# A change to a kernel

A Trainium2 kernel in raw Bass. Each change is traced through the code before it is run; then its result is given, and at the end why.

## The inputs

From the reference program:

~~~python
D_MODEL = 1024
BATCH = 1
SEQ = 2048
DEPTH = 1
GRID_W = 64
CTX_LEN = 256
N_MIXERS = 3
N_ATTN_LAYERS = len(range(0, DEPTH, N_MIXERS))
N_LRU_LAYERS = len(range(1, DEPTH, N_MIXERS))
N_CONV_LAYERS = len(range(2, DEPTH, N_MIXERS))
HEAD_DIM = 64
N_HEADS = D_MODEL // HEAD_DIM
N_KV_HEADS = 4
GROUP = N_HEADS // N_KV_HEADS
WINDOW = 128
BLOCK = 128
ROPE_BASE = 10000.0
D_RNN = D_MODEL
LRU_BLOCK_W = 256
N_LRU_BLOCKS = D_RNN // LRU_BLOCK_W
LRU_CONV_W = 4
LRU_CONV_PAD = (LRU_CONV_W // 2, LRU_CONV_W - 1 - LRU_CONV_W // 2)
LRU_C = 8.0
CONV_K = 31
CONV_PAD = (CONV_K // 2, CONV_K // 2)
N_EXPERTS = 16
D_FF_EXPERT = 2 * D_MODEL
EC_CAPACITY_FACTOR = 2
DEEPNORM_ALPHA = (2 * DEPTH) ** 0.25
DEEPNORM_BETA = (8 * DEPTH) ** -0.25
LN_EPS = 1e-5
NEG_INF = -1e30
kernel_name = "hybrid_interleaved_diffusion_trunk"
~~~

The reference program's inputs, by name, type and shape:

~~~text
x: float32 [1, 2048, 1024]
c: float32 [1, 1024]
ctx: float32 [1, 256, 1024]
c_ctx: float32 [1024]
ada_w: float32 [1, 1024, 6144]
ada_b: float32 [1, 6144]
ln1_g: float32 [1, 1024]
ln1_b: float32 [1, 1024]
ln2_g: float32 [1, 1024]
ln2_b: float32 [1, 1024]
attn_w_qkv: float32 [1, 1024, 1536]
attn_sink: float32 [1, 16]
attn_w_o: float32 [1, 1024, 1024]
lru_w_in: float32 [0, 1024, 2048]
lru_conv_w: float32 [0, 4, 1024]
lru_conv_b: float32 [0, 1024]
lru_gate_a_w: float32 [0, 2, 4, 256, 256]
lru_gate_a_b: float32 [0, 2, 1024]
lru_gate_x_w: float32 [0, 2, 4, 256, 256]
lru_gate_x_b: float32 [0, 2, 1024]
lru_lambda: float32 [0, 2, 1024]
lru_w_out: float32 [0, 1024, 1024]
conv_w_in: float32 [0, 1024, 2048]
conv_b_in: float32 [0, 2048]
conv_dw_w: float32 [0, 31, 1024]
conv_dw_b: float32 [0, 1024]
conv_ln_g: float32 [0, 1024]
conv_ln_b: float32 [0, 1024]
conv_w_out: float32 [0, 1024, 1024]
conv_b_out: float32 [0, 1024]
moe_router: float32 [1, 1024, 16]
moe_w1: float32 [1, 16, 1024, 2048]
moe_w3: float32 [1, 16, 1024, 2048]
moe_w2: float32 [1, 16, 2048, 1024]
~~~

## The kernel

This version passes the check below. Parts that the changes do not touch are left out, as marked.

~~~python
from contextlib import ExitStack
import concourse.bass as bass
from concourse import mybir
F32 = mybir.dt.float32
F32R = mybir.dt.float32r
BF16 = mybir.dt.bfloat16
F16 = mybir.dt.float16
U32 = mybir.dt.uint32
I32 = mybir.dt.int32
ALU = mybir.AluOpType
ACT = mybir.ActivationFunctionType
AX_X = mybir.AxisListType.X
P = 128
BANK = 512
# ... lines 15 to 17 left out
        _, self.T, self.D = x.shape
        self.CTX = ctx.shape[1]
        self.H = attn_sink.shape[1]
        self.DH = self.D // self.H
        self.QKV = attn_w_qkv.shape[2]
        self.G = (self.QKV // self.DH - self.H) // 2
        self.HG = self.H // self.G
        self.E = moe_router.shape[2]
        self.F = moe_w1.shape[3]
        self.CAP = 2 * self.T // self.E
        self.NT = self.T // P
        self.NC = self.CTX // P
        self.KD = self.D // P
        self.MOD = ada_w.shape[2]
        self.WIN = 3 * P
# ... lines 33 to 36 left out
def wait(eng, sem, value):
    if isinstance(value, int) and value <= 0:
        return
    eng.wait_ge(sem, value)
# ... lines 41 to 49 left out
def modulation(nc, d, io, scratch, const, wqkv_hi, wqkv_lo):
    RING = 3
# ... lines 52 to 54 left out
    with ExitStack() as ctx:
        sb = lambda n, s, t=F32: ctx.enter_context(nc.sbuf_tensor(n, s, t))
        sem = lambda n: ctx.enter_context(nc.semaphore(n))
# ... lines 58 to 60 left out
        bias = [sb(f"bias{q}", [2, BANK]) for q in range(RING)]
        mod = [sb(f"mod{q}", [2, BANK]) for q in range(RING)]
        w_raw = sb("w_raw", [P, d.KD, BANK])
        ps = [ctx.enter_context(nc.psum_tensor(f"mod_ps{q}", [P, BANK], F32)) for q in range(RING)]
# ... lines 65 to 129 left out
def projection(nc, d, io, scratch, const, wqkv_hi, wqkv_lo, k_ctx, v_ctx):
# ... lines 131 to 133 left out
    HALF = d.DH // 2
    FILL = 4
    NB = 3
    def fills_before(s):
        return 2 * s if isinstance(s, int) and s <= S0 else 2 * S0 + 6 * (s - S0)
    with ExitStack() as ctx:
        sb = lambda n, s, t=F32: ctx.enter_context(nc.sbuf_tensor(n, s, t))
        psum = lambda n, s: ctx.enter_context(nc.psum_tensor(n, s, F32))
        sem = lambda n: ctx.enter_context(nc.semaphore(n))
        rows = sb("mod_rows", [P, 4, d.D])
        x_in = [sb(f"x_in{b}", [P, d.D]) for b in range(2)]
# ... lines 145 to 158 left out
        ps_t = [psum(f"ps_t{b}", [P, FILL, P]) for b in range(NB)]
        rows_loaded, rows_ready, tables_loaded = sem("rows_loaded"), sem("rows_ready"), sem("tables_loaded")
        x_loaded = [sem(f"x_loaded{b}") for b in range(2)]
# ... lines 162 to 165 left out
        turned, moved = sem("turned"), sem("moved")
# ... lines 167 to 169 left out
        def run(eng, step, ahead=0):
# ... lines 171 to 188 left out
        def _(sp):
# ... lines 190 to 199 left out
            def load(s, b):
                wait(sp, modulated, s - 1)
                src = io["x"][0, bass.ds((s - S0) * P, P), :] if is_latent(s) else io["ctx"][0, s * P:(s + 1) * P, :]
# ... lines 203 to 249 left out
        def _(act):
            def step(s, b):
                if in_range(s):
                    act.wait_ge(x_turned, s + 1)
                    wait(act, projected, s - 1)
                    act.activation(u_hi[b][:], ps_x[:], ACT.Copy).then_inc(u_hi_done, 1)
                t = s - 1
                if in_range(t):
# ... lines 258 to 262 left out
                    else:
                        v_hi = v_ctx[:, t, :, 0:d.DH]
                    act.activation(v_hi, ps_q[:, ROT:d.QKV].rearrange("p (g n) -> p g n", g=d.G),
                                   ACT.Copy).then_inc(v_hi_done, 1)
                t = s - 2
                if in_range(t):
                    if is_latent(t):
                        wait(act, k_stored, 16 * (t - S0))
                        wait(act, q_stored, 16 * (t - S0))
                        act.wait_ge(pads_stored, 64)
                    for f, (is_q, h) in enumerate(fill_plan(t)):
                        bank = ps_t[bank_of(t, f)]
                        act.wait_ge(turned, fills_before(t) + f + 1)
                        if is_q:
                            dst, src = qt_out[:, h:h + FILL, :], bank[:]
# ... lines 278 to 284 stand in the diff
                    wait(act, turned, fills_before(t))
                    if is_latent(t):
                        act.activation(q_split[:, :, 0, :], rot_a[:, 0:d.H, :], ACT.Copy)
                    act.activation(k_split[:, :, 0, :, :], copies(rot_a[:, d.H:HK, :], 2, 2),
                                   ACT.Copy).then_inc(hi_done, 1)
            run(act, step)
        @block.vector
        def _(dve):
            dve.memset(qt_out[:, 0:2 * d.G, :], 0.0).then_inc(zeroed, 1)
            dve.wait_ge(rows_loaded, 64)
            dve.tensor_scalar(rows[:, 0:4:2, :], rows[:, 0:4:2, :], 1.0, None, ALU.add).then_inc(rows_ready, 1)
            dve.wait_ge(tables_loaded, 32)
            def step(s, b):
                if in_range(s):
                    dve.wait_ge(u_hi_done, s + 1)
                    wait(dve, projected, s - 1)
                    dve.tensor_tensor(u_lo[b][:], ps_x[:], u_hi[b][:].bitcast(F32), ALU.subtract).then_inc(u_lo_done, 1)
                t = s - 1
                if in_range(t):
# ... lines 304 to 306 left out
                    heads = ps_q[:, 0:ROT].rearrange("p (h n) -> p h n", n=d.DH)
                    if is_latent(t):
                        wait(dve, added, t)
                        cs = cos[:, bass.ds(t - S0, 1), :].broadcast_to([P, HK, d.DH])
                        dve.tensor_tensor(rot_a[:], heads, cs, ALU.mult)
                        for to, of in ((0, 1), (1, 0)):
                            sn = sin[:, bass.ds(t - S0, 1), to * HALF:(to + 1) * HALF].broadcast_to([P, HK, HALF])
                            last = dve.tensor_tensor(rot_b[:, :, to * HALF:(to + 1) * HALF],
# ... lines 315 to 335 left out
        def _(pe):
            def step(s, b):
                if in_range(s):
                    pe.wait_ge(modulated, s + 1)
                    wait(pe, u_lo_done, s)
                    for k in range(d.KD):
                        last = pe.transpose(ps_x[:, k, :], x_mod[b][:, k * P:(k + 1) * P], const["ident"][:])
                    last.then_inc(x_turned, 1)
                t = s - 1
                if in_range(t):
# ... lines 346 to 350 left out
                    for n in range(0 if is_latent(t) else 2, 3):
                        cols = slice(n * BANK, (n + 1) * BANK)
                        for k in range(d.KD):
                            for i, (u, w) in enumerate(((u_hi, wqkv_hi), (u_hi, wqkv_lo), (u_lo, wqkv_hi))):
                                last = pe.matmul(ps_q[:, cols], u[c][:, k, :], w[:, k, cols],
                                                 start=(k == 0 and i == 0), stop=(k == d.KD - 1 and i == 2))
                    last.then_inc(projected, 1)
                t = s - 2
                if in_range(t):
                    pe.wait_ge(hi_done, t + 1)
                    pe.wait_ge(lo_done, t + 1)
                    for f, (is_q, h) in enumerate(fill_plan(t)):
                        bank = ps_t[bank_of(t, f)]
                        wait(pe, moved, fills_before(t) + f + 1 - NB)
                        for i in range(FILL):
                            src = q_split[:, h + i, :, :] if is_q else k_split[:, h + i // 2, i % 2, :, :]
                            last = pe.transpose(bank[:, i, :], src.rearrange("p a n -> p (a n)").bitcast(F32),
                                                const["ident"][:])
                        last.then_inc(turned, 1)
            run(pe, step)
def attention(nc, d, io, scratch, const, k_ctx, v_ctx, aff):
    SLOT = 2 * BANK
    W0, W1, C1 = BANK - d.WIN, BANK, BANK + d.CTX
# ... lines 374 to 380 stand in the diff
        psum = lambda n, s: ctx.enter_context(nc.psum_tensor(n, s, F32))
        sem = lambda n: ctx.enter_context(nc.semaphore(n))
# ... lines 383 to 393 stand in the diff
        o_sum = sb("o_sum", [P, HP, P])
        o_hi = sb("o_hi", [P, HP, P], F32R)
        o_lo = sb("o_lo", [P, HP, P], F32R)
        z = sb("z", [P, d.D])
        t_out = sb("t_out", [P, d.D])
        r_out = sb("r_out", [P, d.D])
        tt = sb("tt", [P, d.KD, P])
        row_g1 = sb("row_g1", [P, d.D])
        row_tg = sb("row_tg", [P, d.D])
        row_tb = sb("row_tb", [P, d.D])
        row_rg = sb("row_rg", [P, d.D])
        row_rb = sb("row_rb", [P, d.D])
# ... lines 406 to 419 stand in the diff
        minus_half = sb("minus_half", [P, 1])
        rstd = sb("rstd", [P, 1])
        lg_t = sb("lg_t", [d.E, P])
        lg_max = sb("lg_max", [P, 1])
        lg_exp = sb("lg_exp", [P, d.E])
        lg_sum = sb("lg_sum", [P, 1])
        lg_inv = sb("lg_inv", [P, 1])
        ps_s = [psum(f"ps_s{b}", [P, SLOT]) for b in range(2)]
        ps_t = [psum(f"ps_pt{b}", [P, HG, P]) for b in range(2)]
        ps_o = psum("ps_o", [P, HG, P])
        ps_y = psum("ps_y", [P, BANK])
        rows_loaded, rows_mid, rows_ready = sem("rows_loaded"), sem("rows_mid"), sem("rows_ready")
# ... lines 432 to 443 stand in the diff
        mv_done, var_done, rstd_done, n_done = sem("mv_done"), sem("var_done"), sem("rstd_done"), sem("n_done")
        scaled, t_done, r_done = sem("scaled3"), sem("t_done"), sem("r_done")
        t_stored, r_stored, aff_stored = sem("t_stored"), sem("r_stored"), sem("aff_stored")
        tt_turned, tt_moved, lg_summed, lg_moved, lg_turned = (sem("tt_turned"), sem("tt_moved"), sem("lg_summed"),
                                                               sem("lg_moved"), sem("lg_turned"))
# ... lines 449 to 466 stand in the diff
            for row, src in ((row_g1, mod[0:1, 2 * d.D:3 * d.D]), (row_tg, io["ln1_g"]), (row_tb, io["ln1_b"]),
                             (row_rg, mod[0:1, 4 * d.D:5 * d.D]), (row_rb, mod[0:1, 3 * d.D:4 * d.D])):
                sp.dma_start(row[:], src.broadcast_to([P, d.D])).then_inc(rows_loaded, 16)
            sp.dma_start(sink[:], io["attn_sink"].broadcast_to([P, d.H])).then_inc(rows_loaded, 16)
# ... lines 471 to 507 stand in the diff
        @block.gpsimd
        def _(pool):
# ... lines 510 to 515 stand in the diff
            pool.affine_select(out=mask[:, 1, :], in_=mask[:, 1, :], compare_op=ALU.is_ge, fill=NEG, base=0,
                               pattern=[[-1, P]], channel_multiplier=1).then_inc(masks_made, 1)
# ... lines 518 to 542 stand in the diff
                        pool.tensor_tensor(r_out[:], r_out[:], row_rb[:], ALU.add).then_inc(r_done, 1)
            run(pool, body)
        @block.scalar
        def _(act):
            for n in range(4):
                cols = slice(n * BANK // 2, (n + 1) * BANK // 2)
                wait(act, wo_hi_done, n)
                wait(act, wo_lo_done, n)
                act.dma_start(wo_raw[:], io["attn_w_o"][0].rearrange("(k p) n -> p k n", p=P)[:, :, cols]).then_inc(wo_loaded, 16)
                act.wait_ge(wo_loaded, 16 * (n + 1))
                act.activation(wo_hi[:, :, cols], wo_raw[:], ACT.Copy).then_inc(wo_hi_done, 1)
# ... lines 554 to 584 stand in the diff
                        act.activation(o_low[:], ps_o[d.DH:P], ACT.Copy).then_inc(o_copied, 1)
                        if pg == G - 1:
# ... lines 587 to 608 stand in the diff
            dve.wait_ge(rows_mid, 3)
            dve.tensor_tensor(row_tg[:], row_tg[:], row_rg[:], ALU.mult).then_inc(rows_mid, 1)
            dve.tensor_tensor(row_tb[:], row_tb[:], row_rg[:], ALU.mult).then_inc(rows_mid, 1)
            dve.wait_ge(rows_mid, 5)
            dve.tensor_tensor(row_tb[:], row_tb[:], row_rb[:], ALU.add).then_inc(rows_mid, 1)
            dve.wait_ge(rows_mid, 6)
            dve.tensor_copy(row_rg[:], z[:]).then_inc(rows_mid, 1)
            dve.tensor_copy(row_rb[:], t_out[:]).then_inc(rows_mid, 1)
            dve.wait_ge(rows_mid, 8)
            dve.sem_inc(rows_ready, 1)
            for n in range(4):
                cols = slice(n * BANK // 2, (n + 1) * BANK // 2)
                dve.wait_ge(wo_hi_done, n + 1)
                dve.tensor_tensor(wo_lo[:, :, cols], wo_raw[:], wo_hi[:, :, cols].bitcast(F32),
                                  ALU.subtract).then_inc(wo_lo_done, 1)
# ... lines 624 to 650 stand in the diff
                dve.wait_ge(pt_hi_done, m + 1)
                wait(dve, pv_done, m - 1)
                dve.tensor_tensor(pt_lo[b][:], ps_t[b][:], pt_hi[b][:].bitcast(F32), ALU.subtract).then_inc(pt_lo_done, 1)
            def join(i, g):
                m = 4 * i + g
                dve.wait_ge(o_copied, m + 1)
                if g == 0:
                    wait(dve, o_lo_done, i)
                for odd in range(2):
                    last = dve.tensor_tensor(o_sum[odd * d.DH:(odd + 1) * d.DH, 2 * g:2 * g + 2, :],
                                             ps_o[0:d.DH, odd:HG:2, :], o_low[:, odd:HG:2, :], ALU.add)
                last.then_inc(o_added, 1)
                if g == G - 1:
# ... lines 664 to 676 stand in the diff
                                         op0=ALU.mult, op1=ALU.add).then_inc(z_done, 1)
                dve.wait_ge(z_done, n + 1)
                dve.bn_stats(stats[:, half, :], z[:, cols]).then_inc(stats_done, 1)
                if half == 1:
                    dve.wait_ge(stats_done, n + 1)
                    apart(dve, const["carried"])
                    dve.bn_aggr(mean_var[:], stats[:].rearrange("p a b -> p (a b)")).then_inc(mv_done, 1)
                    dve.wait_ge(mv_done, t + 1)
# ... lines 685 to 737 stand in the diff
                b = (KB * g + j) % 2
                if j == 0:
# ... lines 740 to 754 stand in the diff
                pe.matmul(ps_o[:], v, pt_lo[b][:], start=False, stop=(j == KB - 1)).then_inc(pv_done, 1)
            def output(t, half):
                cols = slice(half * BANK, (half + 1) * BANK)
# ... lines 758 to 803 stand in the diff
    NE = d.NT * d.E
    with ExitStack() as ctx:
        sb = lambda n, s, t=F32: ctx.enter_context(nc.sbuf_tensor(n, s, t))
        psum = lambda n, s: ctx.enter_context(nc.psum_tensor(n, s, F32))
        sem = lambda n: ctx.enter_context(nc.semaphore(n))
        ones = sb("ones_bf", [P, P], BF16)
        upto = sb("upto_bf", [P, P], BF16)
        bit = sb("bit", [P, 1], I32)
        best = sb("best", [P, d.E])
        cand = sb("cand", [P, d.E])
        kept = sb("kept", [P, d.E])
        reach = sb("reach", [P, d.NT, d.E], BF16)
        count = sb("count", [P, d.E], BF16)
        above = sb("above", [P, d.NT, d.E], BF16)
        equal = sb("equal", [P, d.NT, d.E], BF16)
        missing = sb("missing", [P, d.E])
        early = sb("early", [P, d.NT, d.E])
        chosen = sb("chosen", [P, d.NT, d.E], BF16)
# ... lines 822 to 824 left out
        tried, compared, counted, summed, judged, raised, halved = (sem("tried"), sem("compared"), sem("counted"),
# ... lines 826 to 883 left out
        def _(pe):
            def rank(of):
                flat = of[:].rearrange("p t e -> p (t e)")
                for back in range(d.NT):
                    last = pe.matmul(ps_r[:, back * d.E:NE], (ones if back else upto)[:], flat[:, 0:NE - back * d.E],
# ... lines 889 to 903 left out
def experts(nc, d, io, scratch, const, slot_of):
    KH = 4
    RAW, RING = 3, 3
# ... lines 907 to 912 left out
    TB = 3
# ... lines 914 to 924 left out
    with ExitStack() as ctx:
        sb = lambda n, s, t=F32: ctx.enter_context(nc.sbuf_tensor(n, s, t))
        psum = lambda n, s: ctx.enter_context(nc.psum_tensor(n, s, F32))
        sem = lambda n: ctx.enter_context(nc.semaphore(n))
# ... lines 929 to 949 left out
        ps_t = [psum(f"ps_et{b}", [P, 2, d.CAP]) for b in range(TB)]
# ... lines 951 to 957 left out
        turned, hi_done, lo_done = sem("e_turned"), sem("e_hi_done"), sem("e_lo_done")
# ... lines 959 to 1127 left out
            def turn(e, f, source):
                n = FILLS * e + f + d.KD // 2
                bank = ps_t[(f + d.KD // 2) % TB]
                wait(pe, lo_done, n - TB + 1)
                for k in range(2):
                    for s in range(NS):
                        last = pe.transpose(bank[:, k, s * P:(s + 1) * P], source(s, k), const["ident"][:])
                return last.then_inc(turned, 1)
# ... lines 1136 to 1185 left out
def final_norm(nc, d, io, scratch, const, out):
    NG = 4
    TG = d.NT // NG
    with ExitStack() as ctx:
        sb = lambda n, s, t=F32: ctx.enter_context(nc.sbuf_tensor(n, s, t))
        sem = lambda n: ctx.enter_context(nc.semaphore(n))
# ... lines 1192 to 1195 left out
        mean_var = [sb(f"mean_var6_{b}", [P, 2]) for b in range(2)]
        var_eps = sb("var_eps6", [P, d.NT])
        rstd = sb("rstd6", [P, d.NT])
        shift = sb("shift6", [P, d.NT])
# ... lines 1200 to 1202 left out
        stats_done, mv_done, var_done, rstd_done, shift_done = (sem("stats_done6"), sem("mv_done6"), sem("var_done6"),
                                                                sem("rstd_done6"), sem("shift_done6"))
        norm_done, gain_done, out_done, stored = sem("norm_done6"), sem("gain_done6"), sem("out_done6"), sem("stored6")
        block = ctx.enter_context(nc.Block())
        def run(eng, step, before=None):
# ... lines 1208 to 1265 left out
def trunk(nc, io, out, stop_after=9):
    d = Dims(*[io[k] for k in ("x", "ctx", "ada_w", "attn_w_qkv", "attn_sink", "moe_router", "moe_w1")])
    scratch = {
        "mod": nc.dram_tensor("mod_scr", (2, d.MOD), F32).ap(),
        "qt": nc.dram_tensor("qt_scr", (d.NT, P, d.H, P), F32).ap(),
        "kt": nc.dram_tensor("kt_scr", (P, d.G, 2, (d.NT + 2) * P), F32).ap(),
        "tok": nc.dram_tensor("tok_scr", (d.T, d.D + d.E), F32).ap(),
        "res": nc.dram_tensor("res_scr", (d.T, d.D), F32).ap(),
# ... lines 1274 to 1276 left out
        sb = lambda n, s, t=F32: ctx.enter_context(nc.sbuf_tensor(n, s, t))
        const = {"ident": sb("ident", [P, P]), "ident_bf": sb("ident_bf", [P, P], BF16),
                 "carried": ctx.enter_context(nc.semaphore("carried"))}
        k_ctx = sb("k_ctx", [P, d.G, 2, d.CTX], F32R)
        v_ctx = sb("v_ctx", [P, d.NC, d.G, 2 * d.DH], F32R)
# ... lines 1282 to 1311 left out
    inv = (np.float32(base) ** (-np.arange(head_dim // 4, dtype=np.float32) / np.float32(head_dim // 4))).astype(np.float32)
# ... lines 1313 to 1325 left out
    io = {name: nc.dram_tensor(f"in_{name}", a.shape, mybir.dt.from_np(a.dtype), kind="ExternalInput").ap()
          for name, a in arrays.items()}
# ... lines 1328 to 1331 left out
~~~

## The check

Each version is built for the chip and then run in the instruction-level simulator with its race detector on. The run must end, and the outputs must be finite and agree with the reference within bounds. A version can fail by a data race, a semaphore race, a deadlock, NaN or inf, wrong values, a read of memory that it has not written, or a refusal by the build. The simulator fills memory that was never written with NaN and refuses most reads of bytes that still belong to an earlier tile.

## Change 1, to the kernel above

~~~diff
--- before.py
+++ after.py
@@ -278,7 +278,7 @@
                         else:
                             src = bank[:].rearrange("p (g s) n -> p g s n", s=2)
                             dst = kt_out[:, h:h + 2] if is_latent(t) else k_ctx[:, h:h + 2, :, t * P:(t + 1) * P]
-                        act.activation(dst, src, ACT.Copy).then_inc(moved, 1)
+                        act.activation(dst, src, ACT.Copy, scale=d.DH ** -0.5 if is_q else 1.0).then_inc(moved, 1)
                 t = s - 1
                 if in_range(t):
                     act.wait_ge(added, t + 1)
@@ -374,7 +374,7 @@
     KEYS = d.WIN + d.CTX
     KB = KEYS // P
     HG, G, NT = d.HG, d.G, d.NT
-    SCALE = d.DH ** -0.5
+    LG = BANK // 2
     HP = d.H // 2
     with ExitStack() as ctx:
         sb = lambda n, s, t=F32: ctx.enter_context(nc.sbuf_tensor(n, s, t))
@@ -383,11 +383,11 @@
         wo_raw = sb("wo_raw", [P, HP, BANK // 2])
         wo_hi = sb("wo_hi", [P, HP, d.D], F32R)
         wo_lo = sb("wo_lo", [P, HP, d.D], F32R)
-        q_in = [sb(f"q_in{g}", [P, HG, P], F32R) for g in range(G)]
-        k_in = [sb(f"k_in{g}", [P, 2, d.WIN], F32R) for g in range(G)]
-        v_in = [sb(f"v_in{g}", [P, 3, 2 * d.DH], F32R) for g in range(G)]
+        q_in = [sb(f"q_in{b}", [P, HG, P], F32R) for b in range(2)]
+        k_in = [sb(f"k_in{b}", [P, 2, d.WIN], F32R) for b in range(2)]
+        v_in = [sb(f"v_in{b}", [P, 3, 2 * d.DH], F32R) for b in range(2)]
         x_in = sb("xa_in", [P, d.D])
-        prob = [sb(f"prob{b}", [P, HG, KEYS]) for b in range(2)]
+        prob = [sb(f"prob{g}", [P, HG, KEYS + 1]) for g in range(G)]
         pt_hi = [sb(f"pt_hi{b}", [P, HG, P], F32R) for b in range(2)]
         pt_lo = [sb(f"pt_lo{b}", [P, HG, P], F32R) for b in range(2)]
         o_low = sb("o_low", [d.DH, HG, P])
@@ -406,14 +406,12 @@
         router = sb("router", [P, d.KD, d.E])
         mask = sb("mask", [P, 3, P], BF16)
         sink = sb("sink", [P, d.H])
-        neg_sink = sb("neg_sink", [P, d.H])
-        neg_max = sb("neg_max", [P, HG])
-        bias = [sb(f"bias_{b}", [P, HG]) for b in range(2)]
-        total = [sb(f"total{b}", [P, HG]) for b in range(2)]
-        sink_in = sb("sink_in", [P, HG])
-        sink_exp = sb("sink_exp", [P, HG])
-        all_sum = sb("all_sum", [P, HG])
-        inv = [sb(f"inv{b}", [P, HG]) for b in range(2)]
+        sink_part = [sb(f"sink_part{n}", [P, d.H], BF16) for n in range(3)]
+        sink_key = sb("sink_key", [P, d.H], BF16)
+        ones = sb("ones3", [P, P], BF16)
+        neg_max = [sb(f"neg_max{b}", [P, HG]) for b in range(2)]
+        total = [sb(f"total{g}", [P, HG]) for g in range(G)]
+        inv = [sb(f"inv{g}", [P, HG]) for g in range(G)]
         stats = sb("stats", [P, 2, 6])
         mean_var = sb("mean_var", [P, 2])
         var_eps = sb("var_eps", [P, 1])
@@ -432,12 +430,11 @@
         masks_made, sink_ready, half_made = sem("masks_made"), sem("sink_ready"), sem("half_made")
         router_loaded = sem("router_loaded")
         wo_loaded, wo_hi_done, wo_lo_done = sem("wo_loaded"), sem("wo_hi_done"), sem("wo_lo_done")
-        qk_loaded = [sem(f"qk_loaded{g}") for g in range(G)]
-        v_loaded = [sem(f"v_loaded{g}") for g in range(G)]
+        qk_loaded = [sem(f"qk_loaded{b}") for b in range(2)]
+        v_loaded = [sem(f"v_loaded{b}") for b in range(2)]
         x_loaded = sem("xa_loaded")
-        scored, maxed, biased, expd = sem("scored"), sem("maxed"), sem("biased"), sem("expd")
-        sink_added, sink_expd, summed, inverted, normed = (sem("sink_added"), sem("sink_expd"), sem("summed"),
-                                                           sem("inverted"), sem("normed"))
+        scored, maxed, expd = sem("scored"), sem("maxed"), sem("expd")
+        inverted, normed = sem("inverted"), sem("normed")
         turned, pt_hi_done, pt_lo_done, pv_done = sem("p_turned"), sem("pt_hi_done"), sem("pt_lo_done"), sem("pv_done")
         o_copied, o_added, o_hi_done, o_lo_done = sem("o_copied"), sem("o_added"), sem("o_hi_done"), sem("o_lo_done")
         y_summed, y_gated, z_done, stats_done = sem("y_summed"), sem("y_gated"), sem("z_done"), sem("stats_done")
@@ -449,18 +446,19 @@
         lg_maxed, lg_expd, lg_inverted, aff_done = sem("lg_maxed"), sem("lg_expd"), sem("lg_inverted"), sem("aff_done")
         block = ctx.enter_context(nc.Block())
         def run(eng, body, ahead=0):
-            for i in range(2):
+            for i in range(3):
                 body(i)
-            with eng.Fori(2, NT - 1) as i:
+            with eng.Fori(3, NT - 1) as i:
                 body(i)
-            for i in range(NT - 1, NT + 2):
+            for i in range(NT - 1, NT + 3):
                 body(i)
         def tile(i):
             return not isinstance(i, int) or 0 <= i < NT
-        def slot(g, h):
-            return (4 * g + h + (2 if g else 0)) % 2
-        def back(i, g):
-            return (i, g - 1) if g else (i - 1, G - 1)
+        ORDER = (("S", 0), ("T", 0), ("S", 1), ("T", 1), ("P", 0), ("T", 2), ("P", 1), ("S", 2), ("T", 3),
+                 ("P", 2), ("T", 4), ("P", 3), ("S", 3), ("P", 4))
+        ORDER_ACT = (("T", 0), ("S", 0), ("T", 1), ("S", 1), ("T", 2), ("T", 3), ("S", 2), ("T", 4), ("S", 3))
+        def shift(i, g, steps):
+            return i + (g + steps) // G, (g + steps) % G
         @block.sync
         def _(sp):
             mod = scratch["mod"]
@@ -471,37 +469,41 @@
             sp.dma_start(router[:], io["moe_router"][0].rearrange("(k p) e -> p k e", p=P)).then_inc(router_loaded, 16)
             def load_qk(i, g):
                 qt = scratch["qt"][bass.ds(i, 1), :, g * HG:(g + 1) * HG, :].rearrange("t p h n -> p (t h) n")
-                sp.dma_start(q_in[g][:].bitcast(F32), qt).then_inc(qk_loaded[g], 16)
-                sp.dma_start(k_in[g][:].bitcast(F32), scratch["kt"][:, g, :, bass.ds(i * P, d.WIN)]).then_inc(qk_loaded[g], 16)
+                sp.dma_start(q_in[g % 2][:].bitcast(F32), qt).then_inc(qk_loaded[g % 2], 16)
+                sp.dma_start(k_in[g % 2][:].bitcast(F32),
+                             scratch["kt"][:, g, :, bass.ds(i * P, d.WIN)]).then_inc(qk_loaded[g % 2], 16)
             def load_v(i, g):
-                sp.dma_start(v_in[g][:].bitcast(F32), scratch["v"][bass.ds(i, 3), :, g, :]
-                             .rearrange("t p n -> p t n")).then_inc(v_loaded[g], 16)
-            for g in range(G):
+                sp.dma_start(v_in[g % 2][:].bitcast(F32), scratch["v"][bass.ds(i, 3), :, g, :]
+                             .rearrange("t p n -> p t n")).then_inc(v_loaded[g % 2], 16)
+            for g in range(2):
                 load_qk(0, g)
                 load_v(0, g)
             def body(i):
                 for g in range(G):
-                    if tile(i + 1) and tile(i):
+                    ni, ng = shift(i, g, 2)
+                    if tile(i) and tile(ni):
                         sp.wait_ge(scored, 16 * i + HG * (g + 1))
-                        load_qk(i + 1, g)
-                    pi, pg = back(i, g)
-                    if tile(pi) and tile(pi + 1):
+                        load_qk(ni, ng)
+                    pi, pg = shift(i, g, -2)
+                    if tile(pi) and tile(i):
                         sp.wait_ge(pv_done, KB * (4 * pi + pg + 1))
-                        load_v(pi + 1, pg)
-                    if g == 1 and tile(i - 2):
-                        t = i - 2
+                        load_v(i, g)
+                    t = i - 1
+                    if g == 1 and tile(t):
+                        wait(sp, z_done, 2 * t)
+                        sp.dma_start(x_in[:], io["x"][0, bass.ds(t * P, P), :]).then_inc(x_loaded, 16)
+                    t = i - 2
+                    if g == 2 and tile(t):
+                        sp.wait_ge(t_done, t + 1)
+                        sp.dma_start(scratch["tok"][bass.ds(t * P, P), 0:d.D], t_out[:]).then_inc(t_stored, 16)
+                    if g == 3 and tile(t):
+                        sp.wait_ge(r_done, t + 1)
+                        sp.dma_start(scratch["res"][bass.ds(t * P, P), :], r_out[:]).then_inc(r_stored, 16)
+                    t = i - 3
+                    if g == 2 and tile(t):
                         sp.wait_ge(aff_done, t + 1)
                         sp.dma_start(scratch["tok"][bass.ds(t * P, P), d.D:d.D + d.E],
                                      aff[:, bass.ds(t, 1), :].rearrange("p t e -> p (t e)")).then_inc(aff_stored, 16)
-                    if g == 0 and tile(i - 2):
-                        t = i - 2
-                        sp.wait_ge(t_done, t + 1)
-                        sp.dma_start(scratch["tok"][bass.ds(t * P, P), 0:d.D], t_out[:]).then_inc(t_stored, 16)
-                        sp.wait_ge(r_done, t + 1)
-                        sp.dma_start(scratch["res"][bass.ds(t * P, P), :], r_out[:]).then_inc(r_stored, 16)
-                    if g == 3 and tile(i):
-                        wait(sp, z_done, 2 * i)
-                        sp.dma_start(x_in[:], io["x"][0, bass.ds(i * P, P), :]).then_inc(x_loaded, 16)
             run(sp, body)
             for s in (t_stored, r_stored, aff_stored):
                 sp.wait_ge(s, 16 * NT)
@@ -510,6 +512,7 @@
             pool.memset(minus_half[:], -0.5).then_inc(half_made, 1)
             pool.memset(mask[:, 0:2, :], 0.0).then_inc(masks_made, 1)
             pool.memset(mask[:, 2, :], NEG).then_inc(masks_made, 1)
+            pool.memset(ones[:], 1.0).then_inc(masks_made, 1)
             pool.wait_ge(masks_made, 1)
             pool.affine_select(out=mask[:, 0, :], in_=mask[:, 0, :], compare_op=ALU.is_ge, fill=NEG, base=0,
                                pattern=[[1, P]], channel_multiplier=-1).then_inc(masks_made, 1)
@@ -518,25 +521,27 @@
             pool.wait_ge(rows_ready, 1)
             def body(i):
                 for g in range(G):
-                    if tile(i):
-                        pool.wait_ge(inverted, 4 * i + g + 1)
+                    pi, pg = shift(i, g, -1)
+                    if tile(pi):
+                        pool.wait_ge(inverted, 4 * pi + pg + 1)
                         apart(pool, const["carried"])
                         for h in range(HG):
-                            last = pool.tensor_scalar(prob[g % 2][:, h, :], prob[g % 2][:, h, :],
-                                                      inv[g % 2][:, h:h + 1], 1.0, ALU.mult, ALU.mult)
+                            last = pool.tensor_scalar(prob[pg][:, h, :], prob[pg][:, h, :],
+                                                      inv[pg][:, h:h + 1], 1.0, ALU.mult, ALU.mult)
                         last.then_inc(normed, 1)
-                    t = i - 1
-                    if tile(t) and g == 2:
+                    t = i - 2
+                    if g == 0 and tile(t):
                         pool.wait_ge(var_done, t + 1)
                         pool.wait_ge(half_made, 1)
                         pool.tensor_tensor(rstd[:], var_eps[:], minus_half[:], ALU.pow).then_inc(rstd_done, 1)
-                    if tile(t) and g == 3:
+                    if g == 1 and tile(t):
                         pool.wait_ge(n_done, t + 1)
                         wait(pool, t_stored, 16 * t)
-                        wait(pool, tt_turned, t)
+                        wait(pool, tt_turned, 2 * t)
                         pool.tensor_tensor(t_out[:], z[:], row_tg[:], ALU.mult).then_inc(scaled, 1)
                         pool.wait_ge(scaled, 2 * t + 1)
                         pool.tensor_tensor(t_out[:], t_out[:], row_tb[:], ALU.add).then_inc(t_done, 1)
+                    if g == 2 and tile(t):
                         wait(pool, r_stored, 16 * t)
                         pool.tensor_tensor(r_out[:], z[:], row_rg[:], ALU.mult).then_inc(scaled, 1)
                         pool.wait_ge(scaled, 2 * t + 2)
@@ -554,31 +559,41 @@
             def exp(i, g, h):
                 n = 16 * i + HG * g + h
                 if h == 0:
-                    wait(act, turned, KB * (4 * i + g - 1))
-                act.wait_ge(biased, n + 1)
-                act.activation(prob[g % 2][:, h, :], ps_s[slot(g, h)][:, W0:C1], ACT.Exp, scale=SCALE,
-                               bias=bias[g % 2][:, h:h + 1], accum_out=total[g % 2][:, h:h + 1]).then_inc(expd, 1)
-                if h == HG - 1:
-                    act.wait_ge(sink_added, 4 * i + g + 1)
-                    act.activation(sink_exp[:], sink_in[:], ACT.Exp).then_inc(sink_expd, 1)
+                    wait(act, turned, KB * (4 * (i - 1) + g + 1))
+                act.wait_ge(maxed, n + 1)
+                act.activation(prob[g][:, h, :], ps_s[h % 2][:, W0:C1 + 1], ACT.Exp,
+                               bias=neg_max[g % 2][:, h:h + 1], accum_out=total[g][:, h:h + 1]).then_inc(expd, 1)
             def part(i, g, j):
                 m = KB * (4 * i + g) + j
                 b = (KB * g + j) % 2
                 act.wait_ge(turned, m + 1)
                 wait(act, pv_done, m - 1)
                 act.activation(pt_hi[b][:], ps_t[b][:], ACT.Copy).then_inc(pt_hi_done, 1)
+            def move_tt(t, half):
+                act.wait_ge(tt_turned, 2 * t + half + 1)
+                if half == 0:
+                    wait(act, lg_summed, t)
+                act.activation(tt[:, 4 * half:4 * half + 4, :], ps_y[:].rearrange("p (k n) -> p k n", n=P),
+                               ACT.Copy).then_inc(tt_moved, 1)
             def body(i):
                 for g in range(G):
-                    pi, pg = back(i, g)
-                    for u in range(3):
-                        if tile(i):
-                            for h in ((0, 1), (2,), (3,))[u]:
-                                exp(i, g, h)
-                        if tile(pi):
-                            part(pi, pg, u)
+                    pi, pg = shift(i, g, -2)
+                    t = i - 3
+                    for what, n in ORDER_ACT:
+                        if tile(t) and g == 0 and (what, n) in (("S", 2), ("S", 3)):
+                            move_tt(t, n - 2)
+                        if tile(t) and g == 1 and (what, n) == ("T", 1):
+                            act.wait_ge(lg_summed, t + 1)
+                            act.activation(lg_t[:], ps_y[0:d.E, 0:P], ACT.Copy).then_inc(lg_moved, 1)
+                        if what == "S" and tile(i):
+                            exp(i, g, n)
+                        if what == "T" and tile(pi):
+                            part(pi, pg, n)
+                    if g == 1 and tile(t):
+                        act.wait_ge(lg_maxed, t + 1)
+                        act.activation(lg_exp[:], ps_y[:, LG:LG + d.E], ACT.Exp, bias=lg_max[:],
+                                       accum_out=lg_sum[:]).then_inc(lg_expd, 1)
                     if tile(pi):
-                        for j in range(3, KB):
-                            part(pi, pg, j)
                         m = 4 * pi + pg
                         act.wait_ge(pv_done, KB * (m + 1))
                         wait(act, o_added, m)
@@ -587,22 +602,18 @@
                             act.wait_ge(o_added, m + 1)
                             wait(act, y_summed, 2 * pi)
                             act.activation(o_hi[:], o_sum[:], ACT.Copy).then_inc(o_hi_done, 1)
-                    t = i - 2
-                    if g == 0 and tile(t):
-                        act.wait_ge(tt_turned, t + 1)
-                        wait(act, lg_summed, t)
-                        act.activation(tt[:], ps_s[0][:].rearrange("p (k n) -> p k n", n=P), ACT.Copy).then_inc(tt_moved, 1)
-                        act.wait_ge(lg_summed, t + 1)
-                        act.activation(lg_t[:], ps_s[1][0:d.E, 0:P], ACT.Copy).then_inc(lg_moved, 1)
-                        act.wait_ge(lg_maxed, t + 1)
-                        act.activation(lg_exp[:], ps_s[1][:, BANK:BANK + d.E], ACT.Exp, bias=lg_max[:],
-                                       accum_out=lg_sum[:]).then_inc(lg_expd, 1)
             run(act, body)
         @block.vector
         def _(dve):
             dve.wait_ge(rows_loaded, 96)
-            dve.tensor_scalar(neg_sink[:], sink[:], -1.0, None, ALU.mult).then_inc(sink_ready, 1)
-            dve.wait_ge(sink_ready, 1)
+            dve.memset(sink_key[:], 0.0).then_inc(sink_ready, 1)
+            for n in range(3):
+                dve.tensor_copy(sink_part[n][:], sink[:]).then_inc(sink_ready, 1)
+                dve.wait_ge(sink_ready, 3 * n + 2 if n else 2)
+                dve.tensor_copy(sink_key[32 * n:32 * n + 1, :], sink_part[n][32 * n:32 * n + 1, :]).then_inc(sink_ready, 1)
+                if n < 2:
+                    dve.tensor_tensor(sink[:], sink[:], sink_part[n][:], ALU.subtract).then_inc(sink_ready, 1)
+                    dve.wait_ge(sink_ready, 3 * n + 4)
             dve.tensor_scalar(row_rg[:], row_rg[:], 1.0, None, ALU.add).then_inc(rows_mid, 1)
             dve.tensor_scalar(z[:], row_tg[:], d.alpha, None, ALU.mult).then_inc(rows_mid, 1)
             dve.tensor_scalar(t_out[:], row_tb[:], d.alpha, None, ALU.mult).then_inc(rows_mid, 1)
@@ -624,27 +635,15 @@
             def score_max(i, g, h):
                 n = 16 * i + HG * g + h
                 dve.wait_ge(scored, n + 1)
-                dve.tensor_reduce(neg_max[:, h:h + 1], ps_s[slot(g, h)][:, W0:C1], AX_X, ALU.max,
-                                  negate=True).then_inc(maxed, 1)
-                dve.wait_ge(maxed, n + 1)
                 if h == 0:
                     wait(dve, expd, HG * (4 * i + g - 1))
-                dve.tensor_scalar(bias[g % 2][:, h:h + 1], neg_max[:, h:h + 1], SCALE,
-                                  neg_sink[:, HG * g + h:HG * g + h + 1], ALU.mult, ALU.min).then_inc(biased, 1)
-                if h == HG - 1:
-                    m = 4 * i + g
-                    dve.wait_ge(biased, n + 1)
-                    wait(dve, sink_expd, m)
-                    dve.tensor_tensor(sink_in[:], bias[g % 2][:], neg_sink[:, HG * g:HG * (g + 1)],
-                                      ALU.subtract).then_inc(sink_added, 1)
+                dve.tensor_reduce(neg_max[g % 2][:, h:h + 1], ps_s[h % 2][:, W0:C1 + 1], AX_X, ALU.max,
+                                  negate=True).then_inc(maxed, 1)
             def invert(i, g):
                 m = 4 * i + g
                 dve.wait_ge(expd, HG * (m + 1))
-                dve.wait_ge(sink_expd, m + 1)
-                dve.tensor_tensor(all_sum[:], total[g % 2][:], sink_exp[:], ALU.add).then_inc(summed, 1)
-                dve.wait_ge(summed, m + 1)
-                wait(dve, normed, m - 1)
-                dve.reciprocal(inv[g % 2][:], all_sum[:]).then_inc(inverted, 1)
+                wait(dve, normed, m - 3)
+                dve.reciprocal(inv[g][:], total[g][:]).then_inc(inverted, 1)
             def part(i, g, j):
                 m = KB * (4 * i + g) + j
                 b = (KB * g + j) % 2
@@ -664,13 +663,16 @@
                     dve.wait_ge(o_hi_done, i + 1)
                     wait(dve, y_summed, 2 * i)
                     dve.tensor_tensor(o_lo[:], o_sum[:], o_hi[:].bitcast(F32), ALU.subtract).then_inc(o_lo_done, 1)
-            def layer_norm_in(t, half):
+            def gate_in(t, half):
                 n = 2 * t + half
                 cols = slice(half * BANK, (half + 1) * BANK)
                 dve.wait_ge(y_summed, n + 1)
                 if half == 0:
                     wait(dve, r_done, t)
                 dve.tensor_tensor(z[:, cols], ps_y[:], row_g1[:, cols], ALU.mult).then_inc(y_gated, 1)
+            def add_in(t, half):
+                n = 2 * t + half
+                cols = slice(half * BANK, (half + 1) * BANK)
                 dve.wait_ge(y_gated, n + 1)
                 dve.wait_ge(x_loaded, 16 * (t + 1))
                 dve.scalar_tensor_tensor(out=z[:, cols], in0=x_in[:, cols], scalar=d.alpha, in1=z[:, cols],
@@ -685,53 +687,57 @@
                     dve.tensor_scalar(var_eps[:], mean_var[:, 1:2], d.eps, None, ALU.add).then_inc(var_done, 1)
             def body(i):
                 for g in range(G):
-                    pi, pg = back(i, g)
-                    for u in range(3):
-                        if tile(i):
-                            for h in ((0, 1), (2,), (3,))[u]:
-                                score_max(i, g, h)
-                        if tile(pi):
-                            part(pi, pg, u)
+                    pi, pg = shift(i, g, -2)
+                    for what, n in ORDER:
+                        if what == "S" and tile(i):
+                            score_max(i, g, n)
+                        if what == "T" and tile(pi):
+                            part(pi, pg, n)
+                        if (what, n) in (("T", 1), ("T", 4)):
+                            add_or_gate = gate_in if n == 1 else add_in
+                            if g == 3 and tile(i - 1):
+                                add_or_gate(i - 1, 0)
+                            if g == 0 and tile(i - 2):
+                                add_or_gate(i - 2, 1)
+                    t = i - 3
+                    if g == 1 and tile(t):
+                        dve.wait_ge(lg_turned, t + 1)
+                        dve.tensor_reduce(lg_max[:], ps_y[:, LG:LG + d.E], AX_X, ALU.max, negate=True).then_inc(lg_maxed, 1)
                     if tile(i):
                         invert(i, g)
-                    if g == 3 and tile(i - 1):
-                        dve.wait_ge(rstd_done, i)
-                        dve.tensor_scalar(z[:], z[:], mean_var[:, 0:1], rstd[:], ALU.subtract, ALU.mult).then_inc(n_done, 1)
                     if tile(pi):
-                        for j in range(3, KB):
-                            part(pi, pg, j)
                         join(pi, pg)
-                    t = i - 2
-                    if g == 0 and tile(t):
-                        dve.wait_ge(lg_turned, t + 1)
-                        dve.tensor_reduce(lg_max[:], ps_s[1][:, BANK:BANK + d.E], AX_X, ALU.max, negate=True).then_inc(lg_maxed, 1)
+                    if g == 1 and tile(t):
                         dve.wait_ge(lg_expd, t + 1)
                         dve.reciprocal(lg_inv[:], lg_sum[:]).then_inc(lg_inverted, 1)
                         dve.wait_ge(lg_inverted, t + 1)
                         dve.tensor_scalar(aff[:, bass.ds(t, 1), :].rearrange("p t e -> p (t e)"), lg_exp[:], lg_inv[:],
                                           None, ALU.mult).then_inc(aff_done, 1)
-                    if g in (1, 2) and tile(i - 1):
-                        layer_norm_in(i - 1, g - 1)
+                    t = i - 2
+                    if g == 0 and tile(t):
+                        dve.wait_ge(rstd_done, t + 1)
+                        dve.tensor_scalar(z[:], z[:], mean_var[:, 0:1], rstd[:], ALU.subtract, ALU.mult).then_inc(n_done, 1)
             run(dve, body)
         @block.tensor
         def _(pe):
-            pe.wait_ge(masks_made, 4)
+            pe.wait_ge(masks_made, 5)
+            pe.wait_ge(sink_ready, 9)
             def scores(i, g, h):
                 n = 16 * i + HG * g + h
-                s = ps_s[slot(g, h)]
+                s, q, k = ps_s[h % 2], q_in[g % 2], k_in[g % 2]
                 if h == 0:
-                    pe.wait_ge(qk_loaded[g], 32 * (i + 1))
+                    pe.wait_ge(qk_loaded[g % 2], 32 * (2 * i + g // 2 + 1))
                 wait(pe, expd, n - 1)
-                if g == 1 and h < 2 and tile(i - 2):
-                    pe.wait_ge(tt_moved if h == 0 else lg_expd, i - 1)
                 for part in range(2):
-                    pe.matmul(s[:, W0:W1], q_in[g][:, h, :], k_in[g][:, part, :], start=(part == 0), stop=False)
+                    pe.matmul(s[:, W0:W1], q[:, h, :], k[:, part, :], start=(part == 0), stop=False)
                 left = 2 if isinstance(i, int) and i == 0 else 0
                 right = 2 if isinstance(i, int) and i == NT - 1 else 1
                 pe.matmul(s[:, W0:W0 + P], const["ident_bf"][:], mask[:, left, :], start=False, stop=False)
                 pe.matmul(s[:, W1 - P:W1], const["ident_bf"][:], mask[:, right, :], start=False, stop=True)
                 for part in range(2):
-                    last = pe.matmul(s[:, W1:C1], q_in[g][:, h, :], k_ctx[:, g, part, :], start=(part == 0), stop=(part == 1))
+                    pe.matmul(s[:, W1:C1], q[:, h, :], k_ctx[:, g, part, :], start=(part == 0), stop=(part == 1))
+                column = HG * g + h
+                last = pe.matmul(s[:, C1:C1 + 1], ones[:], sink_key[:, column:column + 1], start=True, stop=True)
                 last.then_inc(scored, 1)
             def turn(i, g, j):
                 m = KB * (4 * i + g) + j
@@ -740,15 +746,15 @@
                     pe.wait_ge(normed, 4 * i + g + 1)
                 wait(pe, pt_lo_done, m - 1)
                 for h in range(HG):
-                    last = pe.transpose(ps_t[b][:, h, :], prob[g % 2][:, h, j * P:(j + 1) * P], const["ident"][:])
+                    last = pe.transpose(ps_t[b][:, h, :], prob[g][:, h, j * P:(j + 1) * P], const["ident"][:])
                 last.then_inc(turned, 1)
             def product(i, g, j):
                 m = KB * (4 * i + g) + j
                 b = (KB * g + j) % 2
                 if j == 0:
-                    pe.wait_ge(v_loaded[g], 16 * (i + 1))
+                    pe.wait_ge(v_loaded[g % 2], 16 * (2 * i + g // 2 + 1))
                     wait(pe, o_added, 4 * i + g)
-                v = v_in[g][:, j, :] if j < 3 else v_ctx[:, j - 3, g, :]
+                v = v_in[g % 2][:, j, :] if j < 3 else v_ctx[:, j - 3, g, :]
                 pe.wait_ge(pt_hi_done, m + 1)
                 pe.matmul(ps_o[:], v, pt_hi[b][:], start=(j == 0), stop=False)
                 pe.wait_ge(pt_lo_done, m + 1)
@@ -758,46 +764,51 @@
                 if half == 0:
                     pe.wait_ge(o_lo_done, t + 1)
                     pe.wait_ge(wo_lo_done, 4)
+                    wait(pe, lg_expd, t - 1)
                 wait(pe, y_gated, 2 * t + half)
                 for k in range(HP):
                     for n, (o, w) in enumerate(((o_hi, wo_hi), (o_hi, wo_lo), (o_lo, wo_hi))):
                         last = pe.matmul(ps_y[:], o[:, k, :], w[:, k, cols], start=(k == 0 and n == 0),
                                          stop=(k == HP - 1 and n == 2))
                 last.then_inc(y_summed, 1)
-            def route(t):
-                pe.wait_ge(t_done, t + 1)
+            def turn_tokens(t, half):
+                if half == 0:
+                    pe.wait_ge(t_done, t + 1)
+                    pe.wait_ge(y_gated, min(2 * t + 4, 2 * NT) if isinstance(t, int) else 2 * t + 4)
+                wait(pe, tt_moved, 2 * t + half)
+                for k in range(4):
+                    cols = slice((4 * half + k) * P, (4 * half + k + 1) * P)
+                    last = pe.transpose(ps_y[:, k * P:(k + 1) * P], t_out[:, cols], const["ident"][:])
+                last.then_inc(tt_turned, 1)
+            def logits(t):
+                pe.wait_ge(tt_moved, 2 * t + 2)
                 pe.wait_ge(router_loaded, 16)
-                pe.wait_ge(expd, 16 * (t + 2) + 4) if tile(t + 2) else pe.wait_ge(expd, 16 * NT)
                 for k in range(d.KD):
-                    last = pe.transpose(ps_s[0][:, k * P:(k + 1) * P], t_out[:, k * P:(k + 1) * P], const["ident"][:])
-                last.then_inc(tt_turned, 1)
-                pe.wait_ge(tt_moved, t + 1)
-                for k in range(d.KD):
-                    last = pe.matmul(ps_s[1][0:d.E, 0:P], router[:, k, :], tt[:, k, :], start=(k == 0), stop=(k == d.KD - 1))
+                    last = pe.matmul(ps_y[0:d.E, 0:P], router[:, k, :], tt[:, k, :], start=(k == 0), stop=(k == d.KD - 1))
                 last.then_inc(lg_summed, 1)
+            def turn_logits(t):
                 pe.wait_ge(lg_moved, t + 1)
                 apart(pe, const["carried"])
-                pe.transpose(ps_s[1][:, BANK:BANK + d.E], lg_t[:], const["ident"][0:d.E, 0:d.E]).then_inc(lg_turned, 1)
+                pe.transpose(ps_y[:, LG:LG + d.E], lg_t[:], const["ident"][0:d.E, 0:d.E]).then_inc(lg_turned, 1)
             def body(i):
                 for g in range(G):
-                    pi, pg = back(i, g)
-                    for u in range(3):
-                        if tile(i):
-                            for h in ((0, 1), (2,), (3,))[u]:
-                                scores(i, g, h)
-                        if tile(pi):
-                            turn(pi, pg, u)
-                            if u:
-                                product(pi, pg, u - 1)
-                    if tile(pi):
-                        for j in range(3, KB + 1):
-                            if j < KB:
-                                turn(pi, pg, j)
-                            product(pi, pg, j - 1)
-                    if g == 0 and tile(i - 2):
-                        route(i - 2)
-                    if g in (1, 2) and tile(i - 1):
-                        output(i - 1, g - 1)
+                    pi, pg = shift(i, g, -2)
+                    t = i - 3
+                    for what, n in ORDER:
+                        if tile(t) and g == 0 and (what, n) in (("S", 2), ("S", 3)):
+                            turn_tokens(t, n - 2)
+                        if tile(t) and g == 1 and (what, n) == ("T", 1):
+                            logits(t)
+                        if tile(t) and g == 1 and (what, n) == ("S", 2):
+                            turn_logits(t)
+                        if what == "S" and tile(i):
+                            scores(i, g, n)
+                        if what == "T" and tile(pi):
+                            turn(pi, pg, n)
+                        if what == "P" and tile(pi):
+                            product(pi, pg, n)
+                    if g in (2, 3) and tile(i - 1):
+                        output(i - 1, g - 2)
             run(pe, body)
 def choice(nc, d, const, aff, slot_of):
     NB = 30
~~~

### Trace

1. Hunks in order.
- Projection copy: ACT.Copy of q gains scale d.DH ** -0.5 (`qt_out`).
- SCALE is removed; LG = BANK // 2 = 256.
- q_in, k_in and v_in go from 4 to 2 buffers. prob goes from 2 to 4, each with KEYS + 1 = 641 columns.
- `sink_part`, `sink_key`, `ones` and `neg_max[2]` arrive, with total and inv at 4 each. bias, sink_in, sink_exp and all_sum go.
- Load semaphores go by parity; biased, sink_added, sink_expd and summed go.
- `run` peels 0..2, loops 3..14 and peels 15..18. `ORDER`, `ORDER_ACT` and `shift` replace slot and back.
- SP: loads run two groups ahead, and x and the stores move.
- Pool: normalises group m-1, with tile work at g 0, 1, 2 for i-2.
- ACT, DVE, PE: products lag two groups, the output is for i-1, and routing for i-3 moves from ps_s to `ps_y`.

2. Sink setup. Do the counts fit? Memset 1, part0 2, wait 2, key row 0 3, subtract 4, wait 4; part1 5, wait 5, row 32 6, subtract 7, wait 7; part2 8, wait 8, row 64 9. PE waits 9. The memset fills all 128 partitions, so `ones` times `sink_key` sums three bf16 pieces to the sink. `ones` is the fifth masks_made increment, and PE waits 5. Both operands are bf16 in SBUF, with one column out.

3. Values. C1 = 768 lies in the slot's second bank; start=True there clears bits, not data, by the Trainium skill's PSUM page, and the group on W1:C1 is closed by then. The read 128..768 is 641 columns, all written. exp gets bias -max with the sink inside both max and sum; the q scale of 0.125 is exact. The mask is now unscaled; NEG's definition is left out, but the mask was multiplied by 0.125 before and is now larger in effect.

4. Space in bytes, printed tensors: wo 73728; q/k/v 13312; x_in 4096; prob 4*10256 = 41024; pt 8192; o_low 2048; o_sum, o_hi, o_lo 12288; z, t_out, r_out 12288; tt 4096; rows 20480; router and mask 1280. That is 192832. The identities and context keys and values add 13056, aff 1024 if it is [P, NT, E] in fp32, and small tensors about 1300: near 208200. Against about 208 KiB (about 212,800 bytes) it fits unless lines left out hold over about 4.6 KB more; slot_of's size is not printed. PSUM: 4+2+1+1 = 8 banks.

5. Group buffers, group m = 4i+g. Loads: PE waits `32 * (2 * i + g // 2 + 1)`; for (1,2) that is 128, the fourth load pair on parity 0. The load for m+2 follows `scored` of m, which needed load m in full, so increments do not mix. v for m is issued after pv_done 5(m-1), and the last reader of that buffer was group m-2. prob[g]: exp waits turned 5(m-3), so group m-4 is turned. inv waits normed m-3. neg_max waits expd 4(m-1), so group m-2 is read. ps_s[h%2]: PE waits expd n-1, so user n-2 is finished, and exp n-2 followed its maxed.

6. Does one slot deadlock? PE: S0 T0 S1 T1 P0 T2 P1 S2 T3 P2 T4 P3 S3 P4. ACT T0 needs PE T0; ACT S0 needs DVE S0. T2 on ACT and DVE needs P0, which needs lo of T0 only. ACT T3 precedes S2; PE T3 needs lo T1 and, through S2, expd of S0. ACT T4 follows S2, whose max DVE takes before T3. PE S3 needs exp S1, P4 needs lo T4. The end copy waits pv_done 5(m+1), the join follows. No cycle.

7. Tile chain at body i. output(i-1,0) at g=2 needs o_lo from slot (i,1). gate_in(i-1,0) at (i,3) needs r_done i-1, made by Pool at (i,2). gate_in(i-2,1) and add_in at (i,0) give var_done; rstd and n_done follow in the same slot. Pool writes t_out at g=1 after tt_turned 2t, met by PE at (i,0). First trip i=2 has t=0, so those waits vanish. x for i-1 waits z_done 2(i-1), met at (i,0). This moves.

8. `ps_y` now has many users. At body i: turn_tokens(i-3,0) at g=0 waits y_gated 2t+4, so gate_in(i-2,1) has read. Half 1 waits tt_moved 2t+1; logits waits 2t+2; turn_logits waits lg_moved. DVE then reads `ps_y[:, LG:LG + d.E]` for lg_max, and ACT reads it for lg_exp. Which PE wait covers those two reads?

9. `wait(pe, lg_expd, t - 1)` in output does. Middle trip i=8: logits of tile 5 are read in (8,1); output(7,0) waits lg_expd 6, covering tile 5. turn_tokens(6,0) in body 9 follows it in PE order.

10. Last trips. Body 16: output(15,0) waits lg_expd 14, tiles 0..13. Body 17 routes tile 14, but `tile(i - 1)` is tile(16), false, so no output runs and nothing on PE waits for lg_expd 15. Body 18: turn_tokens(15,0) waits t_done 16, y_gated min(34, 32) = 32, and tt_moved 30.

11. Might one of these imply the reads indirectly? y_gated 32 comes from slot (17,0), before DVE's reduce in (17,1). tt_moved 30 is move_tt(14,1), also (17,0), before ACT's lg_exp. t_done 16 needs n_done 16, which DVE issues at the end of (17,0), plus t_stored 240 and tt_turned 30, all earlier. Pool's normed work has ended by then. None follows lg_maxed 15 or lg_expd 15. The transposes write columns 0..511 of the bank, including 256..271, so after lg_turned 15 the DVE and ACT reads are unordered against PE's write. The body of `apart` is left out; it is called before turn_logits, so it cannot wait for a read of that result.

12. Does half 1 matter? It waits tt_moved 31, after lg_exp in ACT order, so it is covered; half 0 is not. Pool's two 1024-wide passes may delay t_done past the reads in time, but timing is no ordering.

13. Weighing: group buffers, counts and sink arithmetic close. The open place is the `ps_y` write by turn_tokens(15,0) against the lg_max and lg_exp reads of tile 14, with no wait between, on a shared bank. The forecast is a data race reported near the attention tail; the remaining doubt is whether the detector judges by ordering or by simulated time.

Verdict before the run: it fails with a data race (chance of passing: 17 in 100).

### Result

The version failed with a data race.

~~~text
PsumBankConflict: PSUM bank conflict (core 0): PE WRITE(ps_y) and the earlier Activation READ(ps_y) both use PSUM bank 7, partitions 0-31, and nothing orders them: the earlier instruction is Activation instruction #901 and engine PE is only synchronized with Activation instructions through #900.
Prior Instruction I-2765 : ACT Activation wait:S[lg_maxed]>=15 out=[dt.float32@lg_exp_set:[[16, 128], [1, 16]], dt.float32@lg_sum_set:[[1, 128], [1, 1]]] in=[dt.float32@ps_y_set+256:[[512, 128], [1, 16]], dt.float32@lg_max_set:[[1, 128], [1, 1]], 1, 0] func=ActivationFunctionType.Exp  update:S[lg_expd]++1
Current Instruction I-5844 :  PE Matmult wait:S[tt_moved]>=30 out=[dt.float32@ps_y_set:[[512, 128], [1, 128]]] in=[dt.float32@ident_set:[[128, 128], [1, 128]], dt.float32@t_out_set:[[1024, 128], [1, 128]]] start_tensor_calc=True stop_tensor_calc=True is_transpose=True tile_size=(128, 128) tile_position=(0, 0) 
~~~

## Trying a fix

Steps 10 and 11 found it. The ACT read waiting `lg_maxed` 15 is tile 14's Exp of `ps_y` at column 256; the PE transpose waiting `tt_moved` 30 is `turn_tokens(15, 0)`. PE knows Activation through #900, while the read is #901. A wait on `lg_expd` in `turn_tokens` covers it.

~~~diff
--- before.py
+++ after.py
@@ -776,4 +776,5 @@
                     pe.wait_ge(t_done, t + 1)
                     pe.wait_ge(y_gated, min(2 * t + 4, 2 * NT) if isinstance(t, int) else 2 * t + 4)
+                    wait(pe, lg_expd, t)
                 wait(pe, tt_moved, 2 * t + half)
                 for k in range(4):
~~~

For t = 15 PE now waits `lg_expd` 15, which follows tile 14's Exp read and, through `lg_maxed` 15, the vector engine's reduce. That Exp is issued in body 17 and needs only earlier PE work, so no cycle arises; for t = 0 the wait is empty. Middle trips already had this order through `output`. No buffer or increment is added. The remaining risk is a hidden fault in the values or in later parts. Chance of passing: 88 in 100.

The patched version passed the check.

The run confirms that the wait closes the reported fault and that the peeled trips still end; the patched version was not run on a chip. It cures the fault. It gives up only the overlap of `turn_tokens(15, 0)` with tile 14's last reads, which was the race. In the middle trips it repeats an order that `output` gives.

## Why change 1 failed

The Trainium skill's PSUM page keeps two engines apart by bank and quadrant, whatever the columns. Before the change, `route` wrote `ps_s[1]` only after `tt_moved` of its own tile, which follows the previous tile's `lg_exp` in ACT order. By that page an overlap in time can raise `PSUM_COLLISION` on a chip and leave wrong data. That overlap is not run.

The trace in hindsight. The forecast was right. Steps 8 to 11 decided it: they found the covering wait in `output`, showed that it stops at `lg_expd` 14, and tested the waits of the last turn one by one. The DVE read that step 11 also named is not in the message. By the printed waits it is exposed as well, and the same added wait covers it, since `lg_exp` waits `lg_maxed`.

One detail of step 2 is wrong: the memset of `ones` is the third `masks_made` increment in Pool's code, not the fifth. It raises the total to five, and PE waits for all five, so nothing followed from the slip.

Step 3 left NEG's value open, step 4 the unprinted tensors, and step 11 reasoned about the unprinted `apart`. The patched version passed, so neither the space nor the masks stood in the way. The message objects to missing ordering, which settles the doubt at the end of step 13.

To carry over. When a change moves several users into one PSUM bank in a software-pipelined loop, check for each write which wait covers the last reads of the bank, and repeat this in the peeled final trips, where the stage that held the covering wait no longer runs.
